# Differential-attention preparation: per-head normalise and rope, early staging of head 0, and rope of heads 2 and 3 deferred into the attention loop

A Trainium2 kernel in Tile, reviewed for correctness before it was run.

## The reference

~~~python
import math
import jax, jax.numpy as jnp
from jax import lax
import numpy as np
D_MODEL = 1024
BATCH = 1
SEQ = 1024
DEPTH = 2
GRID_W = 64
EPS = 1e-6
ROPE_THETA = 10000.0
Q_BLOCK = 128
MLA_HEADS = 6
MLA_NOPE = 64
MLA_ROPE = 32
MLA_V = 64
MLA_QK = MLA_NOPE + MLA_ROPE
Q_LORA = 256
KV_LORA = 128
MLA_WIDTH = MLA_HEADS * MLA_V
NA_HEADS = 6
NA_DIM = 64
NA_WIDTH = NA_HEADS * NA_DIM
NA_KR_MAX = 8
NA_KC = 16
DIFF_HEADS = 4
DIFF_QK = 32
DIFF_V = 2 * DIFF_QK
DIFF_WIDTH = DIFF_HEADS * DIFF_V
MIX_WIDTH = MLA_WIDTH + NA_WIDTH + DIFF_WIDTH
IN_SIZES = (Q_LORA, KV_LORA, MLA_ROPE, 3 * NA_WIDTH, 3 * DIFF_WIDTH, MLA_WIDTH, NA_WIDTH, DIFF_WIDTH)
N_IN = sum(IN_SIZES)
IN_SPLITS = tuple(sum(IN_SIZES[:i + 1]) for i in range(len(IN_SIZES) - 1))
kernel_name = "hybrid_mla_natten_diff_encoder"
def rms_norm(x, g):
    xf = x.astype(jnp.float32)
    y = xf * lax.rsqrt(jnp.mean(xf * xf, axis=-1, keepdims=True) + EPS)
    return (y * g.astype(jnp.float32)).astype(x.dtype)
def rope_tables(seq_len, dim):
    inv = ROPE_THETA ** (-jnp.arange(0, dim, 2, dtype=jnp.float32) / dim)
    ang = jnp.arange(seq_len, dtype=jnp.float32)[:, None] * inv[None, :]
    return jnp.cos(ang), jnp.sin(ang)
def apply_rope(x, cos, sin):
    half = x.shape[-1] // 2
    shape = (1, x.shape[1]) + (1,) * (x.ndim - 3) + (half,)
    cs, sn = cos.reshape(shape), sin.reshape(shape)
    xf = x.astype(jnp.float32)
    x1, x2 = xf[..., :half], xf[..., half:]
    return jnp.concatenate([x1 * cs - x2 * sn, x2 * cs + x1 * sn], axis=-1).astype(x.dtype)
def blocked_attention(q, k, v, scale):
    B, S, H, d = q.shape
    dv = v.shape[-1]
    nb = S // Q_BLOCK
    qb = q.reshape(B, nb, Q_BLOCK, H, d).transpose(1, 0, 2, 3, 4)
    def one(qi):
        s = jnp.einsum('bqhd,bkhd->bhqk', qi, k, preferred_element_type=jnp.float32) * scale
        p = jax.nn.softmax(s, axis=-1)
        return jnp.einsum('bhqk,bkhe->bqhe', p.astype(v.dtype), v)
    out = lax.map(one, qb)
    return out.transpose(1, 0, 2, 3, 4).reshape(B, S, H, dv)
def blocked_diff_attention(q, k, v, lam, scale):
    B, S, H, _, d = q.shape
    dv = v.shape[-1]
    nb = S // Q_BLOCK
    qb = q.reshape(B, nb, Q_BLOCK, H, 2, d).transpose(1, 0, 2, 3, 4, 5)
    def one(qi):
        s = jnp.einsum('bqhnd,bkhnd->bhnqk', qi, k, preferred_element_type=jnp.float32) * scale
        p = jax.nn.softmax(s, axis=-1)
        a = p[:, :, 0] - lam * p[:, :, 1]
        return jnp.einsum('bhqk,bkhe->bqhe', a.astype(v.dtype), v)
    out = lax.map(one, qb)
    return out.transpose(1, 0, 2, 3, 4).reshape(B, S, H, dv)
def neighborhood_attention(q, k, v, rpb, scale):
    B, S, H, d = q.shape
    rows = S // GRID_W
    kr = min(NA_KR_MAX, rows)
    kc = NA_KC
    qg = q.reshape(B, rows, GRID_W, H, d)
    kg = k.reshape(B, rows, GRID_W, H, d)
    vg = v.reshape(B, rows, GRID_W, H, d)
    col = jnp.arange(GRID_W)
    col_start = jnp.clip(col - kc // 2, 0, GRID_W - kc)
    col_idx = col_start[:, None] + jnp.arange(kc)[None, :]
    dc = col_idx - col[:, None] + (NA_KC - 1)
    def one(r):
        r0 = jnp.clip(r - kr // 2, 0, rows - kr)
        q_r = lax.dynamic_index_in_dim(qg, r, axis=1, keepdims=False)
        k_r = lax.dynamic_slice_in_dim(kg, r0, kr, axis=1)[:, :, col_idx]
        v_r = lax.dynamic_slice_in_dim(vg, r0, kr, axis=1)[:, :, col_idx]
        dr = r0 + jnp.arange(kr) - r + (NA_KR_MAX - 1)
        bias = rpb[:, dr[:, None, None], dc[None, :, :]]
        s = jnp.einsum('bchd,brcjhd->bhcrj', q_r, k_r, preferred_element_type=jnp.float32) * scale
        s = s + bias.transpose(0, 2, 1, 3)[None].astype(jnp.float32)
        p = jax.nn.softmax(s.reshape(B, H, GRID_W, kr * kc), axis=-1).reshape(B, H, GRID_W, kr, kc)
        return jnp.einsum('bhcrj,brcjhd->bchd', p.astype(v.dtype), v_r)
    out = lax.map(one, jnp.arange(rows))
    return out.transpose(1, 0, 2, 3, 4).reshape(B, S, H, d)
def hybrid_layer(x, c, layer_idx, ada_w, ada_b, norm_g, w_in, q_lat_g, w_uq, kv_lat_g, w_ukv,
                 mla_q_g, mla_k_g, na_q_g, na_k_g, na_rpb, diff_q_g, diff_k_g,
                 lam_q1, lam_k1, lam_q2, lam_k2, subln_g, w_out,
                 cos_mla, sin_mla, cos_diff, sin_diff):
    B, S, _ = x.shape
    mod = jax.nn.silu(c) @ ada_w + ada_b
    shift, scale, gate = jnp.split(mod, 3, axis=-1)
    h = rms_norm(x, norm_g) * (1.0 + scale[:, None, :]) + shift[:, None, :]
    proj = h @ w_in
    c_q, c_kv, k_pe, na_qkv, diff_qkv, g_mla, g_na, g_diff = jnp.split(proj, IN_SPLITS, axis=-1)
    q = (rms_norm(c_q, q_lat_g) @ w_uq).reshape(B, S, MLA_HEADS, MLA_QK)
    kv = (rms_norm(c_kv, kv_lat_g) @ w_ukv).reshape(B, S, MLA_HEADS, MLA_NOPE + MLA_V)
    k_nope, v_mla = kv[..., :MLA_NOPE], kv[..., MLA_NOPE:]
    k = jnp.concatenate([k_nope, jnp.broadcast_to(k_pe[:, :, None, :], (B, S, MLA_HEADS, MLA_ROPE))], axis=-1)
    q = rms_norm(q, mla_q_g)
    k = rms_norm(k, mla_k_g)
    q = jnp.concatenate([q[..., :MLA_NOPE], apply_rope(q[..., MLA_NOPE:], cos_mla, sin_mla)], axis=-1)
    k = jnp.concatenate([k[..., :MLA_NOPE], apply_rope(k[..., MLA_NOPE:], cos_mla, sin_mla)], axis=-1)
    o_mla = blocked_attention(q, k, v_mla, MLA_QK ** -0.5).reshape(B, S, MLA_WIDTH)
    qn, kn, vn = jnp.split(na_qkv, 3, axis=-1)
    qn = rms_norm(qn.reshape(B, S, NA_HEADS, NA_DIM), na_q_g)
    kn = rms_norm(kn.reshape(B, S, NA_HEADS, NA_DIM), na_k_g)
    vn = vn.reshape(B, S, NA_HEADS, NA_DIM)
    o_na = neighborhood_attention(qn, kn, vn, na_rpb, NA_DIM ** -0.5).reshape(B, S, NA_WIDTH)
    qd, kd, vd = jnp.split(diff_qkv, 3, axis=-1)
    qd = apply_rope(rms_norm(qd.reshape(B, S, DIFF_HEADS, 2, DIFF_QK), diff_q_g), cos_diff, sin_diff)
    kd = apply_rope(rms_norm(kd.reshape(B, S, DIFF_HEADS, 2, DIFF_QK), diff_k_g), cos_diff, sin_diff)
    vd = vd.reshape(B, S, DIFF_HEADS, DIFF_V)
    lam_init = 0.8 - 0.6 * math.exp(-0.3 * layer_idx)
    f32 = jnp.float32
    lam = (jnp.exp(jnp.sum(lam_q1.astype(f32) * lam_k1.astype(f32)))
           - jnp.exp(jnp.sum(lam_q2.astype(f32) * lam_k2.astype(f32))) + lam_init)
    o_d = blocked_diff_attention(qd, kd, vd, lam, DIFF_QK ** -0.5)
    o_d = (rms_norm(o_d, subln_g) * (1.0 - lam_init)).reshape(B, S, DIFF_WIDTH)
    y = jnp.concatenate([o_mla * jax.nn.silu(g_mla),
                         o_na * jax.nn.silu(g_na),
                         o_d * jax.nn.silu(g_diff)], axis=-1) @ w_out
    return x + gate[:, None, :] * y
def setup_inputs(seed: int = 0) -> dict:
    key = jax.random.key(seed)
    ks = jax.random.split(key, 24)
    f32 = jnp.float32
    L = DEPTH
    def nrm(k, shape, s):
        return jax.random.normal(k, shape, f32) * s
    def gain(k, shape):
        return 1.0 + 0.05 * jax.random.normal(k, shape, f32)
    return {
        "x": jax.random.normal(ks[0], (BATCH, SEQ, D_MODEL), f32),
        "c": jax.random.normal(ks[1], (BATCH, D_MODEL), f32),
        "ada_w": nrm(ks[2], (L, D_MODEL, 3 * D_MODEL), 0.5 * D_MODEL ** -0.5),
        "ada_b": nrm(ks[3], (L, 3 * D_MODEL), 0.02),
        "norm_g": gain(ks[4], (L, D_MODEL)),
        "w_in": nrm(ks[5], (L, D_MODEL, N_IN), D_MODEL ** -0.5),
        "q_lat_g": gain(ks[6], (L, Q_LORA)),
        "w_uq": nrm(ks[7], (L, Q_LORA, MLA_HEADS * MLA_QK), Q_LORA ** -0.5),
        "kv_lat_g": gain(ks[8], (L, KV_LORA)),
        "w_ukv": nrm(ks[9], (L, KV_LORA, MLA_HEADS * (MLA_NOPE + MLA_V)), KV_LORA ** -0.5),
        "mla_q_g": gain(ks[10], (L, MLA_QK)),
        "mla_k_g": gain(ks[11], (L, MLA_QK)),
        "na_q_g": gain(ks[12], (L, NA_DIM)),
        "na_k_g": gain(ks[13], (L, NA_DIM)),
        "na_rpb": nrm(ks[14], (L, NA_HEADS, 2 * NA_KR_MAX - 1, 2 * NA_KC - 1), 0.1),
        "diff_q_g": gain(ks[15], (L, DIFF_QK)),
        "diff_k_g": gain(ks[16], (L, DIFF_QK)),
        "lam_q1": nrm(ks[17], (L, DIFF_QK), 0.1),
        "lam_k1": nrm(ks[18], (L, DIFF_QK), 0.1),
        "lam_q2": nrm(ks[19], (L, DIFF_QK), 0.1),
        "lam_k2": nrm(ks[20], (L, DIFF_QK), 0.1),
        "subln_g": gain(ks[21], (L, DIFF_V)),
        "w_out": nrm(ks[22], (L, MIX_WIDTH, D_MODEL), MIX_WIDTH ** -0.5),
    }
def reference(x, c, ada_w, ada_b, norm_g, w_in, q_lat_g, w_uq, kv_lat_g, w_ukv,
              mla_q_g, mla_k_g, na_q_g, na_k_g, na_rpb, diff_q_g, diff_k_g,
              lam_q1, lam_k1, lam_q2, lam_k2, subln_g, w_out):
    S = x.shape[1]
    cos_mla, sin_mla = rope_tables(S, MLA_ROPE)
    cos_diff, sin_diff = rope_tables(S, DIFF_QK)
    h = x
    for i in range(DEPTH):
        h = hybrid_layer(h, c, i, ada_w[i], ada_b[i], norm_g[i], w_in[i], q_lat_g[i], w_uq[i],
                         kv_lat_g[i], w_ukv[i], mla_q_g[i], mla_k_g[i], na_q_g[i], na_k_g[i],
                         na_rpb[i], diff_q_g[i], diff_k_g[i], lam_q1[i], lam_k1[i], lam_q2[i],
                         lam_k2[i], subln_g[i], w_out[i], cos_mla, sin_mla, cos_diff, sin_diff)
    return h
_drawn_inputs = setup_inputs
def setup_inputs(seed=0):
    import zlib
    import numpy as np
    out = dict(_drawn_inputs(seed))
    spreads = {}
    factors = {'ada_b': 4.734,
     'norm_g': 7.898,
     'q_lat_g': 8.0,
     'w_uq': 4.107,
     'kv_lat_g': 8.0,
     'mla_q_g': 8.0,
     'mla_k_g': 8.0,
     'na_q_g': 8.0,
     'na_k_g': 8.0,
     'na_rpb': 8.0,
     'diff_q_g': 8.0,
     'diff_k_g': 8.0,
     'lam_q1': 8.0,
     'lam_k1': 8.0,
     'lam_q2': 8.0,
     'lam_k2': 8.0,
     'subln_g': 8.0}
    for name, (base, spread) in spreads.items():
        noise = np.random.default_rng([zlib.crc32(name.encode()), seed]).standard_normal(out[name].shape)
        drawn = base * np.exp(spread * noise) if base else spread * noise
        out[name] = __import__('jax').numpy.asarray(drawn.astype(out[name].dtype))
    for name, factor in factors.items():
        out[name] = (out[name] * factor).astype(out[name].dtype)
    return out
~~~

## The kernel before

This version passed the check below.

Parts that the change does not touch are left out, as marked.

~~~python
import math
from contextlib import ExitStack
from functools import partial
import numpy as np
import concourse.bass as bass
import concourse.tile as tile
from concourse import mybir
from concourse.masks import make_identity
from concourse._compat import with_exitstack
F32 = mybir.dt.float32
F32R = mybir.dt.float32r
AF = mybir.ActivationFunctionType
ALU = mybir.AluOpType
AX = mybir.AxisListType
S = 1024
D = 1024
NT = 8
EPS = 1e-6
NEG = -1.0e30
N_IN = 3360
C_LAT, C_NA, C_DIFF, C_GATE = 0, 416, 1568, 2336
MLA_H, NA_H, DIFF_H = 6, 6, 4
OPT = dict(
    T=2,
    hl=(1, 3, 5, 7, 9, 11, 13, 15),
    na=dict(lead=10, tlead=11, ahead=4, delay=0.0, step=0.0),
    late=((0, 8, 0, 12, 4), (0, 0, 0, 8, 0)),
    next=dict(banks="FOFOFOFO", lo=(0, 1, 2, 3)),
    norms=(((0, 2), "V"), ((2, 2), "G")), ropes=((0, 2), (2, 2)), nas=(4, 5), vafter=2,
    gate=dict(plan=(6,) * 8 + (3, 2, 3, 3) * 34, turn=(2, 3, 4, 6), stage=(1, 2, 3, 5), defer=1, ev="A"),
    mla=dict(order="nkqKQ", lat="V", p=3, lead=6, setup=0.0, ahead=2, delay=0.0, step=0.0, fstep=0.0, vlag=0.0),
    wo=dict(lead=13.0, step=1.4, dve=()),
)
NA_CHUNKS = [(0, 2), (0, 3), (1, 3), (2, 3), (3, 3), (4, 3), (5, 3), (6, 2)]
@with_exitstack
def hybrid_encoder_kernel(
    ctx: ExitStack,
    tc: tile.TileContext,
    x: bass.AP,
    c: bass.AP,
    ada_w: bass.AP,
    ada_b: bass.AP,
    norm_g: bass.AP,
    w_in: bass.AP,
    q_lat_g: bass.AP,
    w_uq: bass.AP,
    kv_lat_g: bass.AP,
    w_ukv: bass.AP,
    mla_q_g: bass.AP,
    mla_k_g: bass.AP,
    na_q_g: bass.AP,
    na_k_g: bass.AP,
    na_rpb: bass.AP,
    diff_q_g: bass.AP,
    diff_k_g: bass.AP,
    lam_q1: bass.AP,
# ... lines 57 to 64 left out
    out: bass.AP,
    depth: int = 2,
    taps: dict | None = None,
):
    nc = tc.nc
    V, A, G, PE = nc.vector, nc.scalar, nc.gpsimd, nc.tensor
    taps = taps or {}
    A.preload_act_table_set("natural_log_exp_and_others")
    cp = ctx.enter_context(tc.tile_pool(name="cp", bufs=1))
    bp = ctx.enter_context(tc.tile_pool(name="bp", bufs=1))
    ps_s = ctx.enter_context(tc.tile_pool(name="ps_s", bufs=2, space=bass.MemoryType.PSUM))
    ps_1 = ctx.enter_context(tc.tile_pool(name="ps_1", bufs=2, space=bass.MemoryType.PSUM))
    dp = ctx.enter_context(tc.tile_pool(name="dp", bufs=1, space=bass.MemoryType.DRAM))
    xmid = dp.tile([S, D], F32, name="xmid")
    nk_d = dp.tile([128, 8, 384], F32, name="nk_d")
    v_d = dp.tile([8, 128, 6, 128], F32, name="v_d")
    wq_d = dp.tile([128, 3072], F32, name="wq_d")
    rpb_pk = dp.tile([depth * NA_H * 15 + 3, 31], F32, name="rpb_pk")
    rpb_rep = dp.tile([depth * NA_H, 129 * 512], F32, name="rpb_rep")
    count = [0]
    def T(pool, tag, shape, dt=F32, bufs=1):
        count[0] += 1
        return pool.tile(shape, dt, tag=tag, name=f"{tag}_{count[0]}", bufs=bufs)
    class Ring:
        def __init__(self, views):
            self.views, self.i = views, 0
# ... lines 91 to 95 left out
    def cut(t, *spans):
        return Ring([t[:, a:b] for a, b in spans])
    def rawtile(shape, dt=F32):
        return T(bp, "raw", shape, dt, bufs=2)
    def psS():
        return T(ps_s, "S", [128, 1024], F32, bufs=2)
    def psT():
        return T(ps_1, "T", [128, 512], F32, bufs=OPT["T"])
    def psF():
        return T(ps_1, "F", [128, 512], F32, bufs=1) if OPT["T"] < 3 else psT()
    def psO():
        return T(ps_1, "O", [128, 512], F32, bufs=1)
    def f(ap):
        return ap.bitcast(F32)
    def tap(name, ap):
        if name in taps:
            nc.sync.dma_start(taps[name], ap)
    def copy_act(o, i, scale=1.0):
        A.activation(o, i, AF.Copy, scale=scale)
    ident = T(cp, "ident", [128, 128])
# ... lines 116 to 140 left out
    def new_hT():
        for th in range(2):
# ... lines 143 to 146 left out
            hT[th] = [t[:, k] for _, t, n in hparts[th] for k in range(n)]
    n1 = [T(bp, t, [128, 3, 1024]) for t in ("n1q", "n1k", "n1v")]
    x0 = [t[:, i] for t in n1 for i in range(3)]
    aux = x0.pop(2)
    stage = [T(bp, "nl", [128, 3328]), T(bp, "nd", [128, 6144])]
    wraw = [rawtile([128, 1024]) for _ in range(2)] + [T(cp, "t4", [128, 1024]), stage[0][:, 2048:3328]]
    wraw = [t[:, 0:832].rearrange("p (k n) -> p k n", k=2) for t in wraw]
    stage = [stage[0][:, i * 1024:(i + 1) * 1024] for i in range(2)] + [stage[1][:, i * 1024:(i + 1) * 1024] for i in range(6)]
    araw = [T(bp, t, [128, 2, 8, 256]) for t in ("R11", "Pb")]
    araw = Ring([t[:, i] for t in araw for i in range(2)] + [t[:, 0:2].rearrange("p a (k n) -> p (a k) n", n=256) for t in n1] + [araw[1][:, 0]])
    ssp = aux[:, 0:256].rearrange("p (k n) -> p k n", n=32)
    G.memset(ssp, 0.0)
    V.tensor_copy(ssp[:, :, 0:1], ssb.unsqueeze(2))
    arow = aux[:, 512:1024]
    vT = [T(cp, f"vT{l}", [128, 48]) for l in range(depth)]
    mod = [T(cp, f"mod{l}", [128, 24]) for l in range(depth)]
    AT = [T(cp, f"AT{l}", [128, 8]) for l in range(depth)]
    def vec_a(l):
        vr = T(cp, "t2", [128, 640])[0:32, 0:128]
        nc.sync.dma_start(vr[0:24], ada_b[l].rearrange("(a b) -> a b", b=128))
# ... lines 167 to 169 left out
        V.tensor_copy(vT[l][:, 0:32], pv[:, 0:32])
    def vec_b(l):
        vr = T(cp, "t2", [128, 640])[0:8, 0:128]
        G.memset(vr, 0.0)
# ... lines 174 to 236 left out
    def rstd_newton(dst, ss, n, width):
# ... lines 238 to 245 left out
        V.tensor_tensor(dst, y, t, ALU.mult)
    def rms_scale(st):
        V.tensor_scalar(st[:, 1:2], st[:, 0:1], 1.0 / D, EPS, ALU.mult, ALU.add)
        A.activation(st[:, 2:3], st[:, 1:2], AF.Ln)
# ... lines 250 to 253 left out
    def norm_tile(l, tt, xt, xr, hbuf):
# ... lines 255 to 267 left out
        for k0, t, n in hparts[th]:
# ... lines 269 to 271 left out
            V.tensor_tensor(lo, h[:, k0:k0 + n], f(hi), ALU.subtract)
    def load_block(l, kp, c0, n, piece, raw=None, o=512, loaded=False, act=False, lo=()):
        raw = rawtile([128, 2, 512]) if raw is None else raw
        pieces = []
# ... lines 276 to 285 left out
        return pieces
    def load_chunk(l, c0, n, piece, raws=(None,) * 4, loaded=(), **kw):
        pieces = []
        for kp in range(4):
# ... lines 290 to 371 left out
    def late_step(n=1):
        for _ in range(n):
            if late:
# ... lines 375 to 378 left out
                else:
                    with tc.issue_after(evicted[0].ins):
                        ada_late(*late.pop(0), late_raw[0]())
    for l in range(depth):
        lam_init = 0.8 - 0.6 * math.exp(-0.3 * l)
        late_raw[0] = None
        Wsg = w_sg or T(bp, "sg", [128, 8, 1024], F32R)
        w_sg = None
        Wp = pbig(F32R)
        Wpb = Wp.rearrange("p (s n) -> p s n", s=4)
        piece = Ring([Wsg[:, i] for i in range(8)] + [Wpb[:, i] for i in range(4)])
        piece.i = 8 * len(w_first)
        gpiece = Ring([Wpb[:, i] for i in range(4)])
        def proj_chunk(c0, n, evict, side=None, piece=piece, o=512, steps=8, banks=()):
            pieces = w_first.pop() if w_first else load_chunk(l, c0, n, piece, o=o)
            for tt in range(8):
                th, tq = tt // 4, tt % 4
                ps = (banks[tt] if tt < len(banks) else psT)()[:, 0:n]
                for k in range(8):
                    hi = hT[th][k][:, 0, tq * 128:(tq + 1) * 128]
                    lo = hT[th][k][:, 1, tq * 128:(tq + 1) * 128]
                    PE.matmul(ps, hi, pieces[k][0], start=(k == 0), stop=False)
                    PE.matmul(ps, hi, pieces[k][1], start=False, stop=False)
                    PE.matmul(ps, lo, pieces[k][0], start=False, stop=(k == 7))
                evict(tt, ps)
                if side:
                    side(tt)
                late_step(steps * (tt + 1) // 8 - steps * tt // 8)
        def sumsq(ps, n, dsts, there=False):
            sq = ps if there else T(cp, "t2", [128, 640])
            ins = A.activation(sq[:, 0:n], ps, AF.Square)
            for lo_, hi_, w, dst in dsts:
                V.tensor_reduce(dst, sq[:, lo_:hi_].rearrange("p (g w) -> p g w", w=w), AX.X, ALU.add)
            return ins
        nlat = T(bp, "nl", [128, 8, 416])
        nd = T(bp, "nd", [128, 8, 768])
        st_lat = T(cp, "st_lat", [128, 3, 8])
        def ev_lat(tt, ps):
# ... lines 417 to 421 left out
        def ev_dqk(tt, ps):
            evicted[0] = V.tensor_copy(nd[:, tt, 0:512], ps)
            ins = sumsq(ps, 512, [(0, 512, 32, st_d[:, tt])])
            if tt >= 2:
# ... lines 426 to 434 left out
        else:
            proj_chunk(C_LAT, 416, ev_lat, banks=[{"F": psF, "O": psO, "S": psS, "T": psT}[b] for b in OPT["next"]["banks"]],
                       steps=OPT["late"][l][0])
        rs_lat = T(cp, "rs_lat", [128, 2, 8])
        rstd_newton(rs_lat[:, 0], st_lat[:, 0], 256, 8)
        rstd_newton(rs_lat[:, 1], st_lat[:, 1], 128, 8)
        for i, (a, b) in ((1, (256, 384)), (0, (0, 128)), (0, (128, 256))):
            src = nlat[:, :, a:b]
            G.tensor_tensor(src, src, rs_lat[:, i].unsqueeze(2).to_broadcast([128, 8, b - a]), ALU.mult)
        def rope_table(dst, gain, scale):
            cosb, sinb = ropet[:, :, 0:16], ropet[:, :, 16:32]
            for i, (tb, col, s) in enumerate(((cosb, 0, scale), (cosb, 16, scale), (sinb, 0, scale), (sinb, 16, -scale))):
                gcol = gain[:, col:col + 16].unsqueeze(1).to_broadcast([128, 8, 16])
                V.scalar_tensor_tensor(dst[:, :, i * 16:(i + 1) * 16], tb, s, gcol, ALU.mult, ALU.mult)
        def rope_apply(eng, dst, src, tb, tmp, shape):
            m = shape
            cb = tb[:, :, 0:32].unsqueeze(2).to_broadcast([128, 8, m, 32])
            sb = tb[:, :, 32:64].unsqueeze(2).to_broadcast([128, 8, m, 32])
            t1, t2 = tmp
            eng.tensor_tensor(t1, src, cb, ALU.mult)
            eng.tensor_tensor(t2, src, sb, ALU.mult)
            eng.tensor_tensor(dst[..., 0:16], t1[..., 0:16], t2[..., 16:32], ALU.add)
            eng.tensor_tensor(dst[..., 16:32], t1[..., 16:32], t2[..., 0:16], ALU.add)
        kv_w = T(bp, "n1k", [128, 3072], F32R)
        wkv = kv_w[:, 0:1536].rearrange("p (l a h n) -> p l a h n", l=2, a=2, h=6)
        vst = Ring([kv_w[:, 1536 + i * 768:2304 + i * 768].rearrange("p (j e n) -> p j e n", e=2, n=128) for i in range(2)])
        raw = rawtile([128, 768])
        nc.sync.dma_start(raw, w_ukv[l])
        raw = raw.rearrange("p (h a n) -> p a h n", h=6, a=2)
        gcol = vT[l][:, 34:35]
        for a in range(2):
            V.tensor_scalar(wkv[:, 0, a], raw[:, a], gcol, None, ALU.mult)
            V.scalar_tensor_tensor(wkv[:, 1, a], raw[:, a], gcol, f(wkv[:, 0, a]), ALU.mult, ALU.subtract)
        lkv = T(bp, "n1v", [128, 2, 1024], F32R)
        nk_t = T(bp, "n1q", [128, 8, 384])
        st_k = T(cp, "st_k", [128, 8, 6])
        rs_k = T(cp, "rs_k", [128, 8, 6])
# ... lines 472 to 476 left out
        def kv_up(tt):
            hi, lo = (lkv[:, i, tt * 128:(tt + 1) * 128] for i in range(2))
            ps = psS()
            for a in range(2):
                o = ps[:, a * 512:a * 512 + 384]
                w0, w1 = (wkv[:, i, a].rearrange("p h n -> p (h n)") for i in range(2))
                PE.matmul(o, hi, w0, start=True, stop=False)
                PE.matmul(o, hi, w1, start=False, stop=False)
                PE.matmul(o, lo, w0, start=False, stop=True)
            V.tensor_copy(nk_t[:, tt], ps[:, 0:384])
            sumsq(ps[:, 0:384], 384, [(0, 384, 64, st_k[:, tt])], True)
            v = vst()
            pv = ps[:, 512:896].rearrange("p (j e n) -> p j e n", e=2, n=64)
            for e in range(2):
                copy_act(v[:, :, e, e * 64:e * 64 + 64], pv[:, :, e])
                V.tensor_tensor(v[:, :, e, 64 - e * 64:128 - e * 64], pv[:, :, e], f(v[:, :, e, e * 64:e * 64 + 64]), ALU.subtract)
            nc.sync.dma_start(v_d[tt], f(v).rearrange("p j e n -> p (j e) n"))
        def k_norm():
            V.tensor_tensor(st_k, st_k, st_lat[:, 2].unsqueeze(2).to_broadcast([128, 8, 6]), ALU.add)
            rstd_newton(rs_k.rearrange("p a b -> p (a b)"), st_k.rearrange("p a b -> p (a b)"), 96, 48)
            nc.sync.dma_start(nk_d, nk_t)
        pt = latent_t(2)
        copy_act(lkv[:, 0], pt)
        V.tensor_tensor(lkv[:, 1], pt, f(lkv[:, 0]), ALU.subtract)
        pts = [latent_t(0), latent_t(1)]
        kper = T(cp, "kper", [128, 8, 32])
        V.tensor_copy(kper, nlat[:, :, 384:416])
        nl = T(bp, "nl", [128, 3328])
        latq = nl[:, 0:2048].rearrange("p (k n) -> p k n", k=2)
        for i in range(2):
            copy_act(latq[:, i], pts[i])
        grow = T(cp, "grow", [128, 3, 32])
        for i, src in enumerate((diff_q_g[l:l + 1], diff_k_g[l:l + 1], mla_k_g[l:l + 1, 64:96])):
            nc.sync.dma_start(grow[:, i], src.partition_broadcast(128))
        rope_table(nd[:, :, 512:576], grow[:, 2], 1.0)
        w = nd[:, :, 576:640].rearrange("p t (a m d) -> p a t m d", a=2, m=1)
        rope_apply(G, kper.unsqueeze(2), kper.unsqueeze(2), nd[:, :, 512:576], (w[:, 0], w[:, 1]), 1)
        dtab = [nl[:, 2048 + i * 512:2560 + i * 512].rearrange("p (t n) -> p t n", t=8) for i in range(2)]
        for i in range(2):
            rope_table(dtab[i], grow[:, i], (32.0 ** -0.5, 1.0)[i])
        def ev_dv(tt, ps):
            copy_act(nd[:, tt, 512:768], ps)
        proj_chunk(C_DIFF, 512, ev_dqk, kv_up, steps=OPT["late"][l][1])
        k_norm()
        rs_d = T(cp, "rs_d", [128, 8, 16])
        rstd_newton(rs_d.rearrange("p a b -> p (a b)"), st_d.rearrange("p a b -> p (a b)"), 32, 128)
        sc = T(bp, "n1v", [128, 3, 1024])
        def rope_src(side, h0, n):
            return nd[:, :, side * 256 + h0 * 64:side * 256 + (h0 + n) * 64].rearrange("p t (m d) -> p t m d", d=32)
        for part, eng in OPT["norms"]:
            h0, n = part
            for side in range(2):
                src, g0 = rope_src(side, h0, n), side * 8 + h0 * 2
                eng = {"G": G, "V": V}.get(eng, eng)
                eng.tensor_tensor(src, src, rs_d[:, :, g0:g0 + 2 * n].unsqueeze(3).to_broadcast([128, 8, 2 * n, 32]), ALU.mult)
        for h0, n in OPT["ropes"]:
            for side in range(2):
                tmp = [sc[:, 1 + i, 0:512 * n].rearrange("p (t m d) -> p t m d", t=8, d=32) for i in range(2)]
                rope_apply(V, rope_src(side, h0, n), rope_src(side, h0, n), dtab[side], tmp, 2 * n)
        halves = Ring([Wsg[:, 4 + i, j * 512:(j + 1) * 512] for i in range(4) for j in range(2)])
        proj_chunk(C_DIFF + 512, 256, ev_dv, piece=halves, o=256, steps=OPT["late"][l][2])
        late_raw[0] = None
        for i in range(1, depth * (l == 0)):
            vec_a(i)
            vec_b(i)
        chained = [None]
        def chain(fn):
            if chained[0] is None:
                ins = fn()
            else:
                with tc.issue_after(chained[0]):
                    ins = fn()
            chained[0] = ins.ins
        obox = {}
        events = []
        def at(key, *fns):
            for fn in fns:
                events.append((key, len(events), fn))
        def run_events():
            for _, _, fn in sorted(events, key=lambda e: e[:2]):
                fn()
            events.clear()
        def transpose_plain(src_cols, dst, n):
            pt = psT()
            def pe():
                for i in range(n):
                    ins = PE.transpose(pt[:, i * 128:(i + 1) * 128], src_cols(i), ident)
                return ins
            chain(pe)
            copy_act(dst, pt[:, 0:n * 128].rearrange("p (k n) -> p k n", n=128))
        def transpose_split(src_cols, hi4, lo4, n):
            pt = psT()
            for i in range(n):
                PE.transpose(pt[:, i * 128:(i + 1) * 128], src_cols(i), ident)
            pv = pt[:, 0:n * 128].rearrange("p (k n) -> p k n", n=128)
            copy_act(hi4, pv)
            V.tensor_tensor(lo4, pv, f(hi4), ALU.subtract)
        def diff_setup():
            n1 = [T(bp, t, [128, 3, 1024], F32R) for t in ("n1k", "n1q", "n1v")]
            fk, fq, fv = ([t[:, i] for i in range(3)] for t in n1)
            pts = [nl[:, 2048:3072], T(cp, "t4", [128, 1024])]
            lrow = T(cp, "t2", [128, 640])[:, 0:128].rearrange("p (a b) -> p a b", a=4)
            for i, src in enumerate((lam_q1, lam_k1, lam_q2, lam_k2)):
                nc.sync.dma_start(lrow[:, i], src[l:l + 1].partition_broadcast(128))
            lam = T(cp, "lam", [128, 4])
            for i in range(2):
                V.tensor_tensor(lrow[:, 2 * i], lrow[:, 2 * i], lrow[:, 2 * i + 1], ALU.mult)
                V.tensor_reduce(lam[:, i:i + 1], lrow[:, 2 * i], AX.X, ALU.add)
            A.activation(lam[:, 0:2], lam[:, 0:2], AF.Exp)
            V.tensor_tensor(lam[:, 2:3], lam[:, 1:2], lam[:, 0:1], ALU.subtract)
            V.tensor_scalar(lam[:, 2:3], lam[:, 2:3], -lam_init, None, ALU.add)
            raws = [rawtile([128, 1024]) for _ in range(2)]
            cols = [sg[:, 3 + i].rearrange("p (k n) -> p k n", k=8) for i in range(3)]
            p0 = [Ring(cols[0:2]), Ring([nd[:, :, 256 * i:256 * i + 128] for i in range(2)])]
            return {"st": Ring(fk[0:2]), "fr": Ring([fk[2], fv[0]] + fq + fv[1:3]), "f": {}, "done": False, "turned": 0, "O": psO(),
                    "p0": p0[0:1] + p0[1:2] * 3, "p1": [cols[2]] * 3 + [nd[:, :, 128:256]],
                    "nlam": lam[:, 2:3], "raw": raws[0], "tmp": cut(raws[1], (0, 512), (512, 1024)).views, "pt": Ring([t.rearrange("p (k n) -> p k n", k=8) for t in pts])}
        def diff_form(h, i):
            m, side = i // 2, i % 2
            c0 = side * 256 + h * 64
            src = nd[:, :, c0:c0 + 64].rearrange("p t (m d) -> p t m d", m=2)
            box = {}
            def stage():
                box["st"] = env["st"]()
                st = box["st"].rearrange("p (t a b d) -> p t a b d", t=8, a=2, b=2)
                s1 = src[:, :, m].unsqueeze(2).to_broadcast([128, 8, 2, 32])
                hi = st[:, :, 0] if side == 0 else st[:, :, :, 0]
                lo = st[:, :, 1] if side == 0 else st[:, :, :, 1]
                V.tensor_copy(hi, s1)
                G.tensor_tensor(lo, s1, f(hi), ALU.subtract)
            def turn(th):
                if th == 0:
                    env["f"][h, side, m] = env["fr"]()
                ps = psT()
                def pe():
                    for t in range(4):
                        c = (th * 4 + t) * 128
                        ins = PE.transpose(ps.bitcast(F32R)[:, t * 128:(t + 1) * 128], box["st"][:, c:c + 128], identr)
                    return ins
                chain(pe)
                copy_act(env["f"][h, side, m][:, th * 512:(th + 1) * 512], ps)
                env["turned"] += th
            return stage, turn
        class DiffItem:
            def __init__(self, i):
                self.h, self.qt = i // 8, i % 8
                self.o = slice(64 * (i % 2), 64 * (i % 2) + 64)
                self.stt = T(cp, "sm", [128, 8], bufs=8)
            def scores(self, m):
                h, stt = self.h, self.stt
                q, k = env["f"][h, 0, m], env["f"][h, 1, m]
                ps = psS()
                def pe():
# ... lines 630 to 634 left out
                V.tensor_reduce(stt[:, m:m + 1], ps, AX.X, ALU.max, negate=True)
                p = env["p1"][h] if m else env["p0"][h]()
                A.activation(p, ps.rearrange("p (k n) -> p k n", k=8), AF.Exp, bias=stt[:, m:m + 1],
                             accum_out=stt[:, 2 + m:3 + m])
# ... lines 639 to 642 left out
                else:
                    V.tensor_tensor(stt[:, 5:6], stt[:, 5:6], env["nlam"], ALU.mult)
                    V.scalar_tensor_tensor(self.p, p, stt[:, 5:6], self.p, ALU.mult, ALU.add)
            def turn(self):
                self.pt = env["pt"]()
                for kh in range(2):
                    ps = psT()
# ... lines 650 to 653 left out
                    chain(pe)
                    copy_act(self.pt[:, kh * 4:kh * 4 + 4], ps.rearrange("p (k n) -> p k n", n=128))
        def diff_values(pair):
            v = nd[:, :, 512 + pair[0].h * 64:576 + pair[0].h * 64]
            qs = slice(pair[0].qt // 2 * 128, (pair[0].qt // 2 + 1) * 128)
            def pe():
                for k in range(8):
                    for it in pair:
                        ins = PE.matmul(env["O"][it.o, qs], v[:, k], it.pt[:, k], start=(k == 0), stop=(k == 7),
                                        skip_group_check=True)
                return ins
            chain(pe)
        def diff_norm(h):
            A.activation(env["tmp"][0], env["O"], AF.Square)
        def diff_norm2(h):
            y, O, e = env["tmp"][0], env["O"], h % 2
            own, other = slice(64 * e, 64 * e + 64), slice(64 - 64 * e, 128 - 64 * e)
            pss = psT()
            chain(lambda: PE.matmul(pss, blk, y, start=True, stop=True))
            A.activation(y, pss, AF.Ln, bias=epst, scale=1.0 / 64)
            A.activation(y, y, AF.Exp, scale=-0.5)
            V.tensor_tensor(y[own], O[own], y[own], ALU.mult)
            z = T(cp, "t2", [128, 640])[:, 0:512]
            V.tensor_tensor(z[own], O[other], y[other], ALU.mult)
            g = sg[own, 6 + h // 2].rearrange("p (t two n) -> p two t n", two=2, n=128)
            for half, w in ((e, y), (1 - e, z)):
                G.tensor_tensor(g[:, half], g[:, half], w[own].rearrange("p (t n) -> p t n", n=128), ALU.mult)
        sg = T(bp, "sg", [128, 8, 1024])
        gw = {}
        def gate_weights(j):
            raw = env["raw"].rearrange("p (k n) -> p k n", k=8)
            c0 = C_GATE + j * 128
            nc.sync.dma_start(raw, w_in[l, :, c0:c0 + 128].rearrange("(k p) n -> p k n", p=128))
            gw[j] = []
            for half in range(2):
                w = gpiece().rearrange("p (l k n) -> p l k n", l=2, k=4)
                V.tensor_copy(w[:, 0], raw[:, half * 4:half * 4 + 4])
                G.tensor_tensor(w[:, 1], raw[:, half * 4:half * 4 + 4], f(w[:, 0]), ALU.subtract)
                gw[j].append(w)
        def gate_unit(j, th):
            ps = psF()
            for k in range(8):
                w = gw[j][k // 4]
                for i, (a, b) in enumerate(((0, 0), (0, 1), (1, 0))):
                    chain(partial(PE.matmul, ps, w[:, a, k % 4], hT[th][k][:, b], start=(k == 0 and i == 0),
                                  stop=(k == 7 and i == 2)))
                    if (k, i) != (7, 2):
                        yield
            g = sg[:, j, th * 512:(th + 1) * 512]
            w = T(cp, "t2", [128, 640])[:, 0:512] if th else env["tmp"][1]
            if OPT["gate"]["ev"] == "V":
                V.tensor_copy(g, ps)
            else:
                copy_act(g, ps)
            A.activation(w, g, AF.Exp, scale=-1.0)
            V.tensor_scalar(w, w, 1.0, 1.0e18, ALU.add, ALU.min)
# ... lines 710 to 716 left out
        def gate_stream(order):
            gate_weights(order[0])
            for i, j in enumerate(order):
                if i + 1 < len(order):
                    gate_weights(order[i + 1])
                else:
                    while env["turned"] < 4 * DIFF_H:
                        yield True
                    nq_weights()
# ... lines 726 to 729 left out
        def gates(n):
# ... lines 731 to 734 left out
            while due[0] > 0:
                due[0] -= 1
                end = next(stream, stream)
                if end is stream or end:
                    due[1] = OPT["gate"]["defer"] - 1
                    return
        st_n = T(cp, "st_d", [128, 8, 16])[:, 0:6].rearrange("p a b -> p (a b)").rearrange("p (a b) -> p a b", b=12)
        rs_n = T(cp, "rs_d", [128, 8, 16])[:, 0:6].rearrange("p a b -> p (a b)").rearrange("p (a b) -> p a b", b=12)
        n1 = {}
        def nq_weights():
            n1["q"] = T(bp, "n1q", [128, 8, 384])
            raws = n1["q"].rearrange("p t n -> p (t n)").rearrange("p (i k n) -> p i k n", k=2, n=256)
            places = [t[:, i * 512:(i + 1) * 512] for t in env["st"].views for i in range(2)]
            places += [Wp[:, i * 512:(i + 1) * 512] for i in range(4)]
            n1["w"] = load_chunk(l, C_NA, 256, Ring(places), [raws[:, i] for i in range(4)], o=256)
        def nq_unit(tt):
            th, ts_ = tt // 4, slice(tt % 4 * 128, (tt % 4 + 1) * 128)
            ps = (psT if env["done"] else psF)()[:, 0:256]
            for k in range(8):
                for i, (a, b) in enumerate(((0, 0), (0, 1), (1, 0))):
                    chain(partial(PE.matmul, ps, hT[th][k][:, a, ts_], n1["w"][k][b], start=(k == 0 and i == 0),
                                  stop=(k == 7 and i == 2)))
                    if (k, i) != (7, 2):
                        yield
            V.tensor_copy(n1["q"][:, tt, 0:256], ps)
            sumsq(n1["q"][:, tt, 0:256], 256, [(0, 256, 64, st_n[:, tt, 0:4])])
            yield True
        env, due = diff_setup(), [0, 0]
        stream = gate_stream((6, 7, 0, 1, 2, 3, 4, 5))
        items = [DiffItem(i) for i in range(8 * DIFF_H)]
        forms_of = [[diff_form(h, i) for i in range(4)] for h in range(DIFF_H)]
        plan = list(OPT["gate"]["plan"])
        for i in range(4):
            stage, turn = forms_of[0][i]
            stage()
            gates(plan.pop(0))
            turn(0)
            gates(plan.pop(0))
            turn(1)
        n = len(items)
        for i in range(-1, n + 1):
            q, nxt = i % 8, forms_of[i // 8 + 1] if 0 <= i < 8 * DIFF_H - 8 else None
            if i + 1 < n:
                items[i + 1].scores(0)
            gates(plan.pop(0))
            if nxt and q in OPT["gate"]["stage"]:
                nxt[OPT["gate"]["stage"].index(q)][0]()
            if i > 1 and q == 1:
                diff_norm2(i // 8 - 1)
            if i + 1 < n:
                items[i + 1].scores(1)
            gates(plan.pop(0))
            if i > 1 and i % 2 == 0:
                diff_values(items[i - 2:i])
                if q == 0:
                    diff_norm(i // 8 - 1)
            gates(plan.pop(0))
            if 0 <= i < n:
                items[i].turn()
            gates(plan.pop(0))
            if nxt and q in OPT["gate"]["turn"]:
                for th in range(2):
                    nxt[OPT["gate"]["turn"].index(q)][1](th)
        gates(16)
        diff_norm2(DIFF_H - 1)
        env["done"] = True
        while next(stream, stream) is not stream:
            pass
        tap(f"sg_{l}", sg)
        if l == 0:
            na_masks()
        Wnd = T(bp, "nd", [128, 6, 1024], F32R)
        nq, nk, nv = n1["q"], T(bp, "n1k", [128, 8, 384]), T(bp, "n1v", [128, 8, 384])
        def ev_nqk(tt, ps):
            evicted[0] = V.tensor_copy(nq[:, tt, 256:384], ps[:, 0:128])
            V.tensor_copy(nk[:, tt], ps[:, 128:512])
            sumsq(ps, 512, [(0, 512, 64, st_n[:, tt, 4:12])])
        def ev_nv(tt, ps):
            copy_act(nv[:, tt], ps)
        if late:
            late_raw[0] = Ring([T(cp, "t4", [128, 8, 128]), nl[:, 2048:3072].rearrange("p (k n) -> p k n", k=8)])
        wide = [Wnd[:, i] for i in range(6)] + [Wpb[:, 2 + i] for i in range(2)]
        proj_chunk(C_NA + 256, 512, ev_nqk, piece=Ring(wide), steps=OPT["late"][l][3])
        evicted[0] = None
        rstd_newton(rs_n.rearrange("p a b -> p (a b)"), st_n.rearrange("p a b -> p (a b)"), 64, 96)
        for i in range(6):
            src = (nq, nk)[i // 3][:, :, (i % 3) * 128:(i % 3 + 1) * 128].rearrange("p t (h d) -> p t h d", h=2)
            G.tensor_tensor(src, src, rs_n[:, :, 2 * i:2 * i + 2].unsqueeze(3).to_broadcast([128, 8, 2, 64]), ALU.mult)
        def na_table(h):
            t = rawtile([128, 768]) if h % 2 else T(cp, "t4", [128, 768])
            tr, te, ti = (t[:, i:i + 384] for i in (0, 384, 0))
            base = rpb_rep[l * NA_H + h]
# ... lines 827 to 829 left out
            for d in range(3):
                G.tensor_tensor(te[:, d], tr.rearrange("p (j y) -> p j y", y=24)[:, :, d * 8:d * 8 + 8],
                                rmask.unsqueeze(2).to_broadcast([128, 16, 8]), ALU.add)
            G.tensor_tensor(ti, te, cmask.rearrange("p (d x) -> p d x", x=8).unsqueeze(2).to_broadcast([128, 3, 16, 8]), ALU.add)
            return t[:, 384:768], t[:, 0:384]
        def na_forms(h, side, th, order):
            e = h % 2
            m, o = (64, 0) if e else (0, 64)
# ... lines 838 to 841 left out
            def pe():
                for t in range(4):
                    src = na_kn[0][:, th * 4 + t].rearrange("p h d -> p (h d)") if side else nq[:, th * 4 + t, ps_]
                    ins = PE.transpose(ps[:, t * 128:(t + 1) * 128], src, ident)
                return ins
            order(pe)
            if side:
                copy_act(khi[:, ns], ps)
                V.tensor_tensor(klo[:, ns], ps, f(khi[:, ns]), ALU.subtract)
            else:
# ... lines 852 to 855 left out
        def na_keys(h):
            if h == 0:
                kn = rawtile([128, 1024]).rearrange("p (t h d) -> p t h d", h=2, d=64)
            else:
                kn = PTf[h % 2][:, 6:8].rearrange("p a (t h d) -> p (a t) h d", h=2, d=64)
            V.tensor_copy(kn, nk[:, :, h * 64:(h + 1) * 64].unsqueeze(2).to_broadcast([128, 8, 2, 64]))
            na_kn[0] = kn
        def na_item(h, p):
# ... lines 864 to 866 left out
            q, khi, klo = (forms[:, 3 * e + i] for i in range(3))
            box = {}
            def first():
                te, ti = na_tabs[h]
                ps = na_s()[:, 0:w]
                ks = slice(c0 * 128, c0 * 128 + w)
                def pe():
                    PE.matmul(ps, q[:, p * 128:(p + 1) * 128], khi[:, ks], start=True, stop=False)
                    return PE.matmul(ps, q[:, p * 128:(p + 1) * 128], klo[:, ks], start=False, stop=True)
                chain(pe)
                tb = te[:, 128:384] if p == 0 else te[:, 0:256] if p == 7 else ti
# ... lines 878 to 883 left out
                ins = G.tensor_scalar(pb[:, 0:w], pb[:, 0:w], stt[:, 2:3], 0.0, ALU.mult, ALU.add)
                if h <= OPT["vafter"]:
                    na_late[0] = ins
                box["p"] = pb
            def second():
                pb = box["p"]
                qs = slice(tq * 128, (tq + 1) * 128)
                transpose_plain(lambda i: pb[:, i * 128:(i + 1) * 128], PTf[qb][:, 0:n, qs], n)
            def third():
                if p == 1:
                    obox["na", h] = psO()
                O = obox["na", h][:, p // 2 * 128:(p // 2 + 1) * 128]
                def pe():
# ... lines 897 to 905 left out
            def finish():
                m = 64 * e
                g = sg[m:m + 64, 3 + h // 2].rearrange("p (t two n) -> p two t n", two=2, n=128)
                for half in range(2):
                    O = obox["na", h][half * 64:half * 64 + 64].rearrange("p (t n) -> p t n", n=128)
                    V.tensor_tensor(g[:, half], g[:, half], O, ALU.mult)
            return first, second, ([third] if p % 2 else []) + ([finish] if p == 7 else [])
        def nv_side(tt):
            nonlocal forms
            if tt == OPT["nas"][0]:
                forms = T(bp, "R0", [128, 8, 1024], F32R)
                for th in range(2):
                    na_forms(0, 0, th, now)
            if tt == OPT["nas"][1]:
                na_keys(0)
                for th in range(2):
# ... lines 922 to 1017 left out
        def mla_item(h, qt):
# ... lines 1019 to 1039 left out
            def second():
# ... lines 1041 to 1044 left out
                PT = mla["PT"][b]
# ... lines 1046 to 1054 left out
            def finish():
                O = box["o"]
# ... lines 1057 to 1167 left out
_INS = ["x", "c", "ada_w", "ada_b", "norm_g", "w_in", "q_lat_g", "w_uq", "kv_lat_g", "w_ukv", "mla_q_g", "mla_k_g",
# ... lines 1169 to 1192 left out
def kernel(**inputs):
# ... lines 1194 to 1197 left out
    for name, a in host_arrays(inputs).items():
        arrays[f"in_{name}_dram"] = a
        args.append(nc.dram_tensor(f"in_{name}_dram", a.shape, F32, kind="ExternalInput").ap())
    args.append(nc.dram_tensor("out_0_dram", (S, D), F32, kind="ExternalOutput").ap())
# ... lines 1202 to 1206 left out
~~~

## The change

The normalise and rope work on the differential queries and keys used to run for all four heads before the value projection. It is now split by head. Heads 0 and 1 are scaled and roped first, and head 0's first two forms are staged before the value projection so that its transposes can start at once. Heads 2 and 3 are scaled early on GpSimd, then roped one side at a time in trips i = 0 to 3 of the attention loop. Scratch moves to `t4` and to gate columns of `sg` that are still idle, and the rope tables are copied into `sg[:, 0]` before the loop reuses their old place.

~~~diff
--- before.py
+++ after.py
@@ -25,9 +25,9 @@
     hl=(1, 3, 5, 7, 9, 11, 13, 15),
     na=dict(lead=10, tlead=11, ahead=4, delay=0.0, step=0.0),
     late=((0, 8, 0, 12, 4), (0, 0, 0, 8, 0)),
     next=dict(banks="FOFOFOFO", lo=(0, 1, 2, 3)),
-    norms=(((0, 2), "V"), ((2, 2), "G")), ropes=((0, 2), (2, 2)), nas=(4, 5), vafter=2,
+    nas=(4, 5), vafter=2,
     gate=dict(plan=(6,) * 8 + (3, 2, 3, 3) * 34, turn=(2, 3, 4, 6), stage=(1, 2, 3, 5), defer=1, ev="A"),
     mla=dict(order="nkqKQ", lat="V", p=3, lead=6, setup=0.0, ahead=2, delay=0.0, step=0.0, fstep=0.0, vlag=0.0),
     wo=dict(lead=13.0, step=1.4, dve=()),
 )
@@ -519,27 +519,8 @@
         proj_chunk(C_DIFF, 512, ev_dqk, kv_up, steps=OPT["late"][l][1])
         k_norm()
         rs_d = T(cp, "rs_d", [128, 8, 16])
         rstd_newton(rs_d.rearrange("p a b -> p (a b)"), st_d.rearrange("p a b -> p (a b)"), 32, 128)
-        sc = T(bp, "n1v", [128, 3, 1024])
-        def rope_src(side, h0, n):
-            return nd[:, :, side * 256 + h0 * 64:side * 256 + (h0 + n) * 64].rearrange("p t (m d) -> p t m d", d=32)
-        for part, eng in OPT["norms"]:
-            h0, n = part
-            for side in range(2):
-                src, g0 = rope_src(side, h0, n), side * 8 + h0 * 2
-                eng = {"G": G, "V": V}.get(eng, eng)
-                eng.tensor_tensor(src, src, rs_d[:, :, g0:g0 + 2 * n].unsqueeze(3).to_broadcast([128, 8, 2 * n, 32]), ALU.mult)
-        for h0, n in OPT["ropes"]:
-            for side in range(2):
-                tmp = [sc[:, 1 + i, 0:512 * n].rearrange("p (t m d) -> p t m d", t=8, d=32) for i in range(2)]
-                rope_apply(V, rope_src(side, h0, n), rope_src(side, h0, n), dtab[side], tmp, 2 * n)
-        halves = Ring([Wsg[:, 4 + i, j * 512:(j + 1) * 512] for i in range(4) for j in range(2)])
-        proj_chunk(C_DIFF + 512, 256, ev_dv, piece=halves, o=256, steps=OPT["late"][l][2])
-        late_raw[0] = None
-        for i in range(1, depth * (l == 0)):
-            vec_a(i)
-            vec_b(i)
         chained = [None]
         def chain(fn):
             if chained[0] is None:
                 ins = fn()
@@ -571,9 +552,9 @@
             pv = pt[:, 0:n * 128].rearrange("p (k n) -> p k n", n=128)
             copy_act(hi4, pv)
             V.tensor_tensor(lo4, pv, f(hi4), ALU.subtract)
         def diff_setup():
-            n1 = [T(bp, t, [128, 3, 1024], F32R) for t in ("n1k", "n1q", "n1v")]
+            n1 = [diff_n1k] + [T(bp, t, [128, 3, 1024], F32R) for t in ("n1q", "n1v")]
             fk, fq, fv = ([t[:, i] for i in range(3)] for t in n1)
             pts = [nl[:, 2048:3072], T(cp, "t4", [128, 1024])]
             lrow = T(cp, "t2", [128, 640])[:, 0:128].rearrange("p (a b) -> p a b", a=4)
             for i, src in enumerate((lam_q1, lam_k1, lam_q2, lam_k2)):
@@ -587,18 +568,18 @@
             V.tensor_scalar(lam[:, 2:3], lam[:, 2:3], -lam_init, None, ALU.add)
             raws = [rawtile([128, 1024]) for _ in range(2)]
             cols = [sg[:, 3 + i].rearrange("p (k n) -> p k n", k=8) for i in range(3)]
             p0 = [Ring(cols[0:2]), Ring([nd[:, :, 256 * i:256 * i + 128] for i in range(2)])]
-            return {"st": Ring(fk[0:2]), "fr": Ring([fk[2], fv[0]] + fq + fv[1:3]), "f": {}, "done": False, "turned": 0, "O": psO(),
+            return {"st": stages, "fr": Ring([fk[2], fv[0]] + fq + fv[1:3]), "f": {}, "done": False, "turned": 0, "O": psO(),
                     "p0": p0[0:1] + p0[1:2] * 3, "p1": [cols[2]] * 3 + [nd[:, :, 128:256]],
                     "nlam": lam[:, 2:3], "raw": raws[0], "tmp": cut(raws[1], (0, 512), (512, 1024)).views, "pt": Ring([t.rearrange("p (k n) -> p k n", k=8) for t in pts])}
         def diff_form(h, i):
             m, side = i // 2, i % 2
             c0 = side * 256 + h * 64
             src = nd[:, :, c0:c0 + 64].rearrange("p t (m d) -> p t m d", m=2)
             box = {}
             def stage():
-                box["st"] = env["st"]()
+                box["st"] = stages()
                 st = box["st"].rearrange("p (t a b d) -> p t a b d", t=8, a=2, b=2)
                 s1 = src[:, :, m].unsqueeze(2).to_broadcast([128, 8, 2, 32])
                 hi = st[:, :, 0] if side == 0 else st[:, :, :, 0]
                 lo = st[:, :, 1] if side == 0 else st[:, :, :, 1]
@@ -677,8 +658,35 @@
             V.tensor_tensor(z[own], O[other], y[other], ALU.mult)
             g = sg[own, 6 + h // 2].rearrange("p (t two n) -> p two t n", two=2, n=128)
             for half, w in ((e, y), (1 - e, z)):
                 G.tensor_tensor(g[:, half], g[:, half], w[own].rearrange("p (t n) -> p t n", n=128), ALU.mult)
+        sc = T(cp, "t4", [128, 1024])
+        def rope_src(side, h0, n):
+            return nd[:, :, side * 256 + h0 * 64:side * 256 + (h0 + n) * 64].rearrange("p t (m d) -> p t m d", d=32)
+        def diff_scale(eng, h0, n):
+            for side in range(2):
+                src, g0 = rope_src(side, h0, n), side * 8 + h0 * 2
+                eng.tensor_tensor(src, src, rs_d[:, :, g0:g0 + 2 * n].unsqueeze(3).to_broadcast([128, 8, 2 * n, 32]), ALU.mult)
+        def diff_rope(h, side, tmp, tabs=dtab):
+            tmp = [t[:, 0:512].rearrange("p (t m d) -> p t m d", t=8, d=32) for t in tmp]
+            rope_apply(V, rope_src(side, h, 1), rope_src(side, h, 1), tabs[side], tmp, 2)
+        diff_n1k = T(bp, "n1k", [128, 3, 1024], F32R)
+        stages = Ring([diff_n1k[:, i] for i in range(2)])
+        forms_of = [[diff_form(h, i) for i in range(4)] for h in range(DIFF_H)]
+        diff_scale(V, 0, 1)
+        for side in range(2):
+            diff_rope(0, side, (sc[:, 0:512], sc[:, 512:1024]))
+            forms_of[0][side][0]()
+        diff_scale(V, 1, 1)
+        for side in range(2):
+            diff_rope(1, side, (sc[:, 0:512], sc[:, 512:1024]))
+        diff_scale(G, 2, DIFF_H - 2)
+        halves = Ring([Wsg[:, 4 + i, j * 512:(j + 1) * 512] for i in range(4) for j in range(2)])
+        proj_chunk(C_DIFF + 512, 256, ev_dv, piece=halves, o=256, steps=OPT["late"][l][2])
+        late_raw[0] = None
+        for i in range(1, depth * (l == 0)):
+            vec_a(i)
+            vec_b(i)
         sg = T(bp, "sg", [128, 8, 1024])
         gw = {}
         def gate_weights(j):
             raw = env["raw"].rearrange("p (k n) -> p k n", k=8)
@@ -758,28 +766,33 @@
                         yield
             V.tensor_copy(n1["q"][:, tt, 0:256], ps)
             sumsq(n1["q"][:, tt, 0:256], 256, [(0, 256, 64, st_n[:, tt, 0:4])])
             yield True
+        copy_act(sg[:, 0], nl[:, 2048:3072])
+        tabs = [sg[:, 0, i * 512:(i + 1) * 512].rearrange("p (t n) -> p t n", t=8) for i in range(2)]
         env, due = diff_setup(), [0, 0]
         stream = gate_stream((6, 7, 0, 1, 2, 3, 4, 5))
         items = [DiffItem(i) for i in range(8 * DIFF_H)]
-        forms_of = [[diff_form(h, i) for i in range(4)] for h in range(DIFF_H)]
         plan = list(OPT["gate"]["plan"])
         for i in range(4):
             stage, turn = forms_of[0][i]
-            stage()
+            if i > 1:
+                stage()
             gates(plan.pop(0))
             turn(0)
             gates(plan.pop(0))
             turn(1)
         n = len(items)
+        ropes = {0: (2, 0), 1: (2, 1), 2: (3, 0), 3: (3, 1)}
         for i in range(-1, n + 1):
             q, nxt = i % 8, forms_of[i // 8 + 1] if 0 <= i < 8 * DIFF_H - 8 else None
             if i + 1 < n:
                 items[i + 1].scores(0)
             gates(plan.pop(0))
             if nxt and q in OPT["gate"]["stage"]:
                 nxt[OPT["gate"]["stage"].index(q)][0]()
+            if i in ropes:
+                diff_rope(*ropes[i], (sg[:, 1], sg[:, 2]), tabs)
             if i > 1 and q == 1:
                 diff_norm2(i // 8 - 1)
             if i + 1 < n:
                 items[i + 1].scores(1)
~~~

## The check

The check is the build for the chip, then a run in the instruction-level simulator with its race detector on. The run must end, and the outputs must be finite and agree with the reference within bounds. The ways it can end:

A. it passes
B. a data race: two accesses to the same memory (SBUF, PSUM or DRAM) that nothing orders, a PSUM bank conflict among them
C. a semaphore race: a wait that different increments can meet, or an increment or clear that is not ordered with a wait and can change what the wait sees
D. deadlock or hang: instructions wait on each other for ever, whether the build finds the cycle, the simulator stops, or the run times out
E. NaN or inf turns up in an output or on the way
F. wrong values: finite, but they differ from the reference by more than the check allows
G. a read of memory that was never written or still holds another tile's data, or an access out of bounds
H. the build refuses the kernel: no space, an operand or instruction that the hardware rules do not allow, or a check of the builder such as low-precision accumulation
I. the chip stops the program with an error

## The review, before the run

**Rope tables and scratch in `sg` (least trusted).** `tabs` lives in `sg[:, 0]` and the rope temporaries in `sg[:, 1]` and `sg[:, 2]`. Those columns are also the outputs of gates 0, 1 and 2. If a gate were evicted before the last rope in code order, the tables would be lost.
- One `gate_unit` issues 8 × 3 = 24 matmuls, so a gate takes two units, about 48 steps. The order is (6, 7, 0, …).
- The prologue spends 8 × 6 = 48 steps, which is gate 6. Each trip then spends 3 + 2 + 3 + 3 = 11.
- Before trip i = 3 the total is 48 + 4 × 11 = 92. The rope at i = 3 comes after that trip's first `gates`, at 95.
- Gate 7 ends at about 96. Gate 0's first write to `sg[:, 0]` is near step 120, in trip 5.
- If the hidden tail of `gate_unit` did not yield, units would be 23 steps and that write would be near 115, still later.
- An early return in `gates` only delays the stream.

Tile orders the later gate write after the rope reads.

**Tables in `nl`.** `env["pt"]` reuses `nl[:, 2048:3072]`, first written by `items[0].turn()`. `copy_act(sg[:, 0], nl[:, 2048:3072])` precedes that in code order. `rope_table` fills 4 × 16 = 64 columns for each of 8 tiles in both tables, so all 1024 columns read are written.

**Slot of `sg`.** The first write is now this copy. It must wait for the release of `Wsg`, whose last readers are the value-projection matmuls through `halves`. Those precede it and do not depend on `sg`, so there is no cycle.

**`t4`.** `sc` is 1024 wide, as the other `t4` tiles shown, and all its uses precede the `t4` in `diff_setup`. A hidden `late_raw` ring might hold an earlier `t4`. The value projection runs with `OPT["late"][l][2]` = 0 in both layers, so `late_step(0)` touches nothing, and `late_raw[0] = None` follows. `vec_a` and the visible part of `vec_b` use `t2`.

**`n1k`.** `diff_n1k` follows `kv_w`, whose last readers are `kv_up`'s matmuls and the DMAs to `v_d`. All of them are issued in the preceding C_DIFF projection. `diff_setup` reuses the same tile and allocates no second one. `nq_weights` still finds `env["st"].views`.

**Staging ring.** The two early calls take views 0 and 1 for (m=0, side 0) and (m=0, side 1), after that side's rope over both m. The loop skips those stages. Form 2 rewrites view 0 after form 0's two turns, and form 3 rewrites view 1 after form 1's. `stage` uses `stages`, not `env`, so layer 0 does not meet an unbound `env` and layer 1 does not take the old one.

**`nd`.** Head 2 is first staged at i = 9 and head 3 at i = 17; their ropes finish by i = 3. Head 1 is roped before the value projection and staged from i = 1. Probabilities written into `nd[:, :, 0:128]` and `[256:384]` begin with item 8, and ropes of heads 2 and 3 touch only `[128:256]` and `[384:512]`.

**`rs_d`.** All `diff_scale` calls precede the first write of `rs_n` on that tag. Group index `side * 8 + h0 * 2` is unchanged.

**Shapes and numerics.** `tmp` is 8 × 2 × 32 = 512, which fits each half of `sc` and each `sg` column. Both temporaries are fully written before `dst` is overwritten in place. The arithmetic is the same as before.

**PSUM, semaphores, space.** No PSUM tile or manual semaphore changes. Tile inserts the waits between V, G and ACT on `nd`, `sg` and `nl`. No new tag is added, and `n1v` loses a tile.

**Names.** `dtab`, `stages`, `diff_n1k` and `sg` are bound before their first use. No visible line still reads `OPT["norms"]` or `OPT["ropes"]`.

Chances: A 90%, B 1%, C 1%, D 2%, E 0.5%, F 2.5%, G 1.5%, H 1%, I 0.5%.

Forecast: A.

## The result

The version passed the check. It also gave the right result on a Trainium2 chip.

## An earlier try

An earlier version of this change gave wrong values:

~~~text
output 0 (1, 1024, 1024): relative error 8.495e-01 (under 2e-2 is asked for); farthest at (0, 714, 37): -44.5687370300293 for 184.0319366455078
~~~

From that version to this one:

~~~diff
--- before.py
+++ after.py
@@ -660,21 +660,21 @@
             for half, w in ((e, y), (1 - e, z)):
                 G.tensor_tensor(g[:, half], g[:, half], w[own].rearrange("p (t n) -> p t n", n=128), ALU.mult)
         sc = T(cp, "t4", [128, 1024])
         def rope_src(side, h0, n):
             return nd[:, :, side * 256 + h0 * 64:side * 256 + (h0 + n) * 64].rearrange("p t (m d) -> p t m d", d=32)
         def diff_scale(eng, h0, n):
             for side in range(2):
                 src, g0 = rope_src(side, h0, n), side * 8 + h0 * 2
                 eng.tensor_tensor(src, src, rs_d[:, :, g0:g0 + 2 * n].unsqueeze(3).to_broadcast([128, 8, 2 * n, 32]), ALU.mult)
-        def diff_rope(h, side, tmp):
+        def diff_rope(h, side, tmp, tabs=dtab):
             tmp = [t[:, 0:512].rearrange("p (t m d) -> p t m d", t=8, d=32) for t in tmp]
-            rope_apply(V, rope_src(side, h, 1), rope_src(side, h, 1), dtab[side], tmp, 2)
+            rope_apply(V, rope_src(side, h, 1), rope_src(side, h, 1), tabs[side], tmp, 2)
         diff_n1k = T(bp, "n1k", [128, 3, 1024], F32R)
         stages = Ring([diff_n1k[:, i] for i in range(2)])
         forms_of = [[diff_form(h, i) for i in range(4)] for h in range(DIFF_H)]
         diff_scale(V, 0, 1)
         for side in range(2):
             diff_rope(0, side, (sc[:, 0:512], sc[:, 512:1024]))
             forms_of[0][side][0]()
         diff_scale(V, 1, 1)
         for side in range(2):
@@ -761,41 +761,43 @@
             for k in range(8):
                 for i, (a, b) in enumerate(((0, 0), (0, 1), (1, 0))):
                     chain(partial(PE.matmul, ps, hT[th][k][:, a, ts_], n1["w"][k][b], start=(k == 0 and i == 0),
                                   stop=(k == 7 and i == 2)))
                     if (k, i) != (7, 2):
                         yield
             V.tensor_copy(n1["q"][:, tt, 0:256], ps)
             sumsq(n1["q"][:, tt, 0:256], 256, [(0, 256, 64, st_n[:, tt, 0:4])])
             yield True
+        copy_act(sg[:, 0], nl[:, 2048:3072])
+        tabs = [sg[:, 0, i * 512:(i + 1) * 512].rearrange("p (t n) -> p t n", t=8) for i in range(2)]
         env, due = diff_setup(), [0, 0]
         stream = gate_stream((6, 7, 0, 1, 2, 3, 4, 5))
         items = [DiffItem(i) for i in range(8 * DIFF_H)]
         plan = list(OPT["gate"]["plan"])
         for i in range(4):
             stage, turn = forms_of[0][i]
             if i > 1:
                 stage()
             gates(plan.pop(0))
             turn(0)
             gates(plan.pop(0))
             turn(1)
         n = len(items)
-        ropes = {3: (2, 0), 4: (2, 1), 6: (3, 0), 7: (3, 1)}
+        ropes = {0: (2, 0), 1: (2, 1), 2: (3, 0), 3: (3, 1)}
         for i in range(-1, n + 1):
             q, nxt = i % 8, forms_of[i // 8 + 1] if 0 <= i < 8 * DIFF_H - 8 else None
             if i + 1 < n:
                 items[i + 1].scores(0)
             gates(plan.pop(0))
             if nxt and q in OPT["gate"]["stage"]:
                 nxt[OPT["gate"]["stage"].index(q)][0]()
             if i in ropes:
-                diff_rope(*ropes[i], (sg[:, 1], sg[:, 2]))
+                diff_rope(*ropes[i], (sg[:, 1], sg[:, 2]), tabs)
             if i > 1 and q == 1:
                 diff_norm2(i // 8 - 1)
             if i + 1 < n:
                 items[i + 1].scores(1)
             gates(plan.pop(0))
             if i > 1 and i % 2 == 0:
                 diff_values(items[i - 2:i])
                 if q == 0:
                     diff_norm(i // 8 - 1)
~~~

## Which parts matter

Each of these was run through the same check:

- the change without its part at lines 29 to 29 (from `norms=(((0, 2), "V"), ((2, 2), "G")), ropes=((0, 2), (2, 2)), nas=(4, `) of the kernel before: passed the check

## Why

**Rope tables outliving their first home.** `dtab` lies in `nl[:, 2048:3072]`. `diff_setup` names the same columns as one view of `env["pt"]`, and `items[i].turn()` writes those views from trip i = 0 on.

The code orders this safely. `copy_act(sg[:, 0], nl[:, 2048:3072])` stands before `diff_setup()` and before any `turn()`, so Tile makes the later writes of `nl` wait for the copy. Inside the loop `diff_rope` is given `tabs`, the copy, and no longer needs `nl`.

The earlier try bears this out. It had the ropes at `{3: (2, 0), 4: (2, 1), 6: (3, 0), 7: (3, 1)}` and always read `dtab[side]`. By trip 3, `turn()` had run for items 0, 1 and 2 and had refilled both `pt` views with transposed probabilities. Tile ordered those accesses too, so there was no race. Heads 2 and 3 were roped with probabilities as cosines and sines, giving finite wrong values: relative error 8.495e-01.

**The copy's own deadline.** `sg[:, 0]` is the output of gate 0, so the copy must be consumed before that gate is evicted.
- A `gate_unit` is 24 matmuls and a gate is two units. The order `(6, 7, 0, ...)` puts the ends of gate 0's halves near steps 120 and 144.
- The prologue takes 8 × 6 = 48 steps and each trip 3 + 2 + 3 + 3 = 11, starting at i = -1.
- The last rope, at i = 3, follows step 48 + 4 × 11 + 3 = 95.
- Step 120 falls in trip 5, which covers steps 115 to 125.

By this count, moving the ropes to `{0: ..., 1: ..., 2: ..., 3: ...}` is as necessary as the copy. With the copy alone and the old trips, the rope at i = 6 comes after step 128. It would read `tabs[0]`, columns 0 to 511, after gate 0's first half had replaced them (not run). With the early trips and `dtab` still read, the ropes from trip 1 or 2 on would meet a `pt` view already written (not run).

**Rope temporaries.** `sg[:, 1]` and `sg[:, 2]` belong to gates 1 and 2, which follow gate 0, so their deadline is later still.

**Early staging.** Head 0's two sides are scaled, roped and staged into views 0 and 1 of `diff_n1k` before the value projection. `if i > 1: stage()` skips those two forms later, so each form is staged once and form 2 returns to view 0 only after form 0's two turns. Staging again without the guard would put forms 0 and 1 in the same views with the same data, wasting work rather than spoiling values (not run). A second `T(bp, "n1k", ...)` in `diff_setup` would be a different story: a new tile on the slot that still holds the staged forms. The line `n1 = [diff_n1k] + [...]` avoids it.

**`nd` in place.** Probabilities enter `nd[:, :, 0:128]` and `[256:384]` with item 8, whose scores are issued in trip 7. Head 1 is staged at i = 1, 2, 3 and 5. Heads 2 and 3 use other columns, and their first stages are at i = 9 and i = 17, after the ropes end at i = 3.

**Options.** The run without the edit of the `norms=... ropes=...` line passed, so deleting those keys has no bearing on the result.

**Not settled.** The earlier try differs from this version in two ways at once, and no run separates them. The step counts rest partly on left-out lines of `gates`, `gate_unit` and `gate_stream`; a pass says the deadline was met, not by how much.

## On a chip

The version gave the right result on a Trainium2 chip, so its correctness there is shown for that run and its inputs. In general, the Trainium skill's VectorE page says that the drain after a Vector instruction does not make a same-engine read of its output safe without a wait; `rope_apply` on V depends on waits of that kind, which Tile inserts. Whether the change saves time is not shown by anything here.

## The review in hindsight

The forecast was right. Two steps decided it. The first was seeing that `env["pt"]` reuses `nl[:, 2048:3072]` and that the `copy_act` into `sg[:, 0]` precedes `items[0].turn()`; this is exactly the place where the earlier try broke. The second was giving the copy a deadline with numbers: last rope after step 95, gate 0's first write near step 120 in trip 5.

The review named the `sg` columns as the place of least trust, and that was well chosen, because by the same count the old trip 6 would have read `tabs[0]` past that deadline (not run); the old trip 7 reads `tabs[1]` near step 139, before gate 0's second half near 144. It also said openly that its count depends on the hidden end of `gate_unit`, and checked that 23 steps instead of 24 would still leave room.

No flaw of consequence stands out. One detail is off: the `t4` tile in `na_table` is 768 wide, not 1024, which is harmless because a tag's slot is sized to its largest tile. The list of `nd` columns, the `t4` order and the `rs_d` reuse all agree with the code.

## What to carry to other kernels

When work is moved later, list every operand it reads, small tables as well as main data, and find the next write to each one's memory in code order. A framework that orders accesses in code order will not report such a slip when the later write goes through a view of the same tile: the earlier try here gave finite wrong values and no race. When the cure is a copy into idle space, count when that space is next written as well, because the copy can trade one deadline for another.
